# A change to a kernel

A Trainium2 kernel in raw Bass. Each change is traced through the code before it is run; then its result is given, and at the end why.

## The inputs

From the reference program:

~~~python
D_MODEL = 1024
BATCH = 1
SEQ = 256
DEPTH = 2
GRID_W = 64
CTX_LEN = 256
N_MIXERS = 2
N_POOL_LAYERS = (DEPTH + 1) // 2
N_DELTA_LAYERS = DEPTH // 2
NORM_EPS = 1e-6
POOL_WINDOWS = (2, 4, 8, 16)
N_POOL_GROUPS = 4
POOL_GROUP = D_MODEL // N_POOL_GROUPS
DN_HEADS = 8
DN_HEAD_DIM = D_MODEL // DN_HEADS
DN_CONV = 5
DN_CHUNK = 64
PEER_HEADS = 8
PEER_KEY_DIM = 256
PEER_N_KEYS = 128
PEER_N_EXPERTS = PEER_N_KEYS ** 2
PEER_TOPK = 16
PEER_BLOCK = 128
kernel_name = "hybrid_pool_deltanet_peer_dit"
_drawn_inputs = setup_inputs
def setup_inputs(seed: int = 0) -> dict:
    key = jax.random.key(seed)
    ks = jax.random.split(key, 24)
    D = D_MODEL
    f32 = jnp.float32
    nrm = lambda k, shape, s: jax.random.normal(k, shape, f32) * s
    dt = jnp.exp(jax.random.uniform(ks[13], (N_DELTA_LAYERS, 2, DN_HEADS), f32,
                                    minval=float(np.log(1e-3)), maxval=float(np.log(1e-1))))
    return {
        "x": nrm(ks[0], (BATCH, SEQ, D), 1.0),
        "c": nrm(ks[1], (BATCH, D), 1.0),
        "ctx": nrm(ks[2], (BATCH, CTX_LEN, D), 1.0),
        "c_ctx": nrm(ks[3], (D,), 1.0),
        "mod_w": nrm(ks[4], (DEPTH, D, 6 * D), 0.5 * D ** -0.5),
        "mod_b": nrm(ks[5], (DEPTH, 6 * D), 0.02),
        "norm1_g": 1.0 + nrm(ks[6], (DEPTH, D), 0.02),
        "norm2_g": 1.0 + nrm(ks[7], (DEPTH, D), 0.02),
        "pool_w": nrm(ks[8], (N_POOL_LAYERS, N_POOL_GROUPS, POOL_GROUP, POOL_GROUP), POOL_GROUP ** -0.5),
        "pool_scale": 1.0 + nrm(ks[9], (N_POOL_LAYERS, D), 0.1),
        "dn_w_in": nrm(ks[10], (N_DELTA_LAYERS, D, 4 * D + 4 * DN_HEADS), D ** -0.5),
        "dn_conv_w": nrm(ks[11], (N_DELTA_LAYERS, DN_CONV, 3 * D), DN_CONV ** -0.5),
        "dn_a_log": jnp.log(jax.random.uniform(ks[12], (N_DELTA_LAYERS, 2, DN_HEADS), f32, minval=1.0, maxval=16.0)),
        "dn_dt_bias": dt + jnp.log(-jnp.expm1(-dt)),
        "dn_norm_g": 1.0 + nrm(ks[14], (N_DELTA_LAYERS, DN_HEAD_DIM), 0.02),
        "dn_w_out": nrm(ks[15], (N_DELTA_LAYERS, D, D), D ** -0.5),
        "peer_wq": nrm(ks[16], (DEPTH, D, PEER_HEADS * PEER_KEY_DIM), D ** -0.5),
        "peer_keys": nrm(ks[17], (DEPTH, PEER_HEADS, 2, PEER_N_KEYS, PEER_KEY_DIM // 2), (PEER_KEY_DIM // 2) ** -0.5),
        "peer_u": nrm(ks[18], (DEPTH, PEER_N_EXPERTS, D), D ** -0.5),
        "peer_v": nrm(ks[19], (DEPTH, PEER_N_EXPERTS, D), 0.5),
        "final_g": 1.0 + nrm(ks[20], (D,), 0.02),
    }
def setup_inputs(seed=0):
    import zlib
    import numpy as np
    out = dict(_drawn_inputs(seed))
    spreads = {}
    factors = {'ctx': 3.055,
     'c_ctx': 4.378,
     'norm1_g': 4.146,
     'norm2_g': 3.287,
     'dn_norm_g': 8.0,
     'final_g': 2.952}
    for name, (base, spread) in spreads.items():
        noise = np.random.default_rng([zlib.crc32(name.encode()), seed]).standard_normal(out[name].shape)
        drawn = base * np.exp(spread * noise) if base else spread * noise
        out[name] = __import__('jax').numpy.asarray(drawn.astype(out[name].dtype))
    for name, factor in factors.items():
        out[name] = (out[name] * factor).astype(out[name].dtype)
    return out
~~~

## The kernel

This version passes the check below. Parts that the changes do not touch are left out, as marked.

~~~python
from contextlib import ExitStack
import numpy as np
import concourse.bass as bass
import concourse.mybir as mybir
F32 = mybir.dt.float32
F32R = mybir.dt.float32r
BF16 = mybir.dt.bfloat16
U32 = mybir.dt.uint32
ACT = mybir.ActivationFunctionType
ALU = mybir.AluOpType
AX = mybir.AxisListType
P = 128
D = 1024
NC = D // P
T = 256
# ... lines 16 to 22 left out
NKEYS = 128
NT = T // P
NQ = 2 * HEADS
NE = NKEYS
# ... lines 27 to 33 left out
OCTET, QUAD = 8, 4
N_OCT = T // OCTET
ACT_GATED = 3
RING = 4
AHEAD = 2
# ... lines 39 to 50 left out
def build(nc, a, out):
    ctx = ExitStack()
    with ctx:
# ... lines 54 to 57 left out
        buf = sb("buf", [P, NE, T])
# ... lines 59 to 70 left out
        cols = sb("cols", [P, 5])
        eps, one, eps_q, inv_d, w_q = (cols[:, i:i + 1] for i in range(5))
        table = sb("table", [P, 10])
        gated1 = sb("gated1", [P, 16, P])
        iota_b = sb("iota_b", [P, P], BF16)
        fin_g2 = sb("fin_g2", [P, NC])
        mark = sb("mark", [P, 16])
# ... lines 78 to 158 left out
        masks = gated1[:, :, :].rearrange("p a b -> p (a b)")
# ... lines 160 to 171 left out
        keys = region(80, (NQ, NKEYS))
# ... lines 173 to 175 left out
        qT = region(96, (NQ, T))
        ytok = region(8, (NT, D))
# ... lines 178 to 185 left out
        pS_pair = ctx.enter_context(nc.psum_tensor("pS", [P, 2, 512], F32))
        pG_pair = ctx.enter_context(nc.psum_tensor("pG", [P, 2, 512], F32))
        pS = [pS_pair[:, i] for i in range(2)]
        pG = [pG_pair[:, i] for i in range(2)]
        banks = [pS[0], pS[1], pG[0], pG[1]]
        def by_head(bank):
            return bank.rearrange("p (h i) -> p h i", h=HEADS)
        ones_mean = inv_d[:, :].to_broadcast([P, P])
        q_weight = w_q[:, :].to_broadcast([P, P])
        raw_in = [sem(f"raw_in{i}") for i in range(RING)]
        hi_ready = sem("hi_ready")
        lo_ready = sem("lo_ready")
        block_done = sem("block_done")
        evacuated = sem("evacuated")
# ... lines 200 to 238 left out
        picksT = sem("picksT")
        e_masked = sem("e_masked")
        e_first = sem("e_first")
        parts_ready = sem("parts_ready")
        first_ready = sem("first_ready")
        rows_gated = sem("rows_gated")
        onehot = sem("onehot")
        gates_mm = sem("gates_mm")
        gated = sem("gated")
        w_hi = sem("w_hi")
        w_lo = sem("w_lo")
        res_in = sem("res_in")
        h_in = sem("h_in")
        out_done = sem("out_done")
        fin_ready = sem("fin_ready")
        y_tok = sem("y_tok")
        y_chan = sem("y_chan")
        def halves(v, *shape):
# ... lines 257 to 266 stand in the diff
        def mod_slot(j):
            if j < RING:
                return raw[j][:, :, :].rearrange("p c e -> p (c e)").rearrange("p (c e) -> p c e", c=2)
            return region(44 + 4 * j, (2, GRP))
        def gate_mod_slot(j):
            return gate_mod[:, j]
        def gate_grp0(g):
            return FRONT_GRP + sum(GATE_GRP[:g])
# ... lines 275 to 280 stand in the diff
        c_in = sem("c_in")
        ab_mm = sem("ab_mm")
        tap_first = sem("tap_first")
        silu_c = sem("silu_c")
        l2_sq = sem("l2_sq")
        l2_mm = sem("l2_mm")
        gl_x = sem("gl_x")
        gl_e = sem("gl_e")
        gl_done = sem("gl_done")
        logs_in = sem("logs_in")
        beta_in = sem("beta_in")
        tabs_built = sem("tabs_built")
# ... lines 293 to 341 left out
        E2 = 2 * (NQ + NE)
        E3 = E2 + NKV + NIN + NC
        class Chain:
# ... lines 345 to 351 left out
            def link(self, ins):
                self.mark(ins)
                self.wait()
            def mark(self, ins):
                self.n += 1
                ins.then_inc(self.s, 1)
            def wait(self):
                self.eng.wait_ge(self.s, self.n if self.base is None else self.i * self.per + self.n)
        @block.sync
        def _(sp):
# ... lines 362 to 382 left out
            def stream(k0, d0, n_blocks):
                with sp.Fori(0, n_blocks // RING) as n:
                    for j in range(RING):
                        sp.wait_ge(lo_ready, RING * n + (k0 + j + 1))
                        sp.dma_start(raw[j][:, :, :], a["blocks"][bass.ds(RING * n + (d0 + j), 1)]
                                     .rearrange("o p c e -> p (o c) e")).then_inc(raw_in[j], 16)
            def stream_peer(g, k0, d0):
                stream(k0, d0, NQ + NE)
                for j in range(RING):
                    if j == AHEAD:
                        sp.wait_ge(block_done, RING + k0 + NQ + NE)
# ... lines 394 to 397 left out
                        sp.wait_ge(gates_mm, N_OCT * (g + 1))
                    sp.wait_ge(lo_ready, k0 + NQ + NE + j + 1)
                    sp.dma_start(raw[j][:, :, :], a["blocks"][d0 + NQ + NE + j]).then_inc(raw_in[j], 16)
                stream(k0 + NQ + NE + RING, d0 + NQ + NE + RING, NE - RING)
# ... lines 402 to 413 left out
        def _(act):
# ... lines 415 to 427 left out
            def norm_root(k):
# ... lines 429 to 431 left out
                s.activation(norm_std[k] if k < 4 else std_c if k == 4 else std, pG[1 if k < 3 else 0][:, 0:T], ACT.Sqrt,
                             bias=eps[:, :]).then_inc(std_ready, 1)
            def split_hi(n, k0, j):
                k = RING * n + (k0 + j) if n is not None else k0 + j
                slot = (k0 + j) % RING
                rounds = (k0 + j) // RING + 1
                act.wait_ge(raw_in[slot], (n + rounds) * 16 if n is not None else 16 * rounds)
                act.wait_ge(block_done, k + 1)
                s.copy(hi[slot][:, :, :], raw[slot][:, :, :]).then_inc(hi_ready, 1)
# ... lines 441 to 443 left out
            def peer(g, k0, e0, last):
                preload(ACT.Gelu)
                def q_blocks(b0, nb):
                    with act.Fori(0, nb // RING) as n:
                        for j in range(RING):
                            split_hi(n, k0 + b0, j + AHEAD)
                            act.wait_ge(block_done, RING * n + (k0 + b0 + j + 1 + RING))
                            s.copy(qT[:, bass.ds(RING * n + (b0 + j), 1), :], pS[j % 2][:, 0:T].unsqueeze(1)).then_inc(evacuated, 1)
                if g < 2:
# ... lines 453 to 459 left out
                    q_blocks(2 * RING, NQ - 2 * RING)
                    preload(ACT.Gelu)
                else:
                    q_blocks(0, NQ)
                def u_blocks(b0, nb):
                    with act.Fori(0, nb // RING) as n:
                        for j in range(RING):
                            split_hi(n, k0 + NQ + b0, j + AHEAD)
                            act.wait_ge(block_done, RING * n + (k0 + NQ + b0 + j + 1 + RING))
                            s.activation(buf[:, bass.ds(RING * n + (b0 + j), 1), :], pS[j % 2][:, 0:T].unsqueeze(1), ACT.Gelu).then_inc(evacuated, 1)
                act.wait_ge(spilled, (32, 48, 64)[g])
                u_blocks(0, U_ROUTE)
# ... lines 472 to 478 stand in the diff
                        tok = 16 * n + (8 * o + t) if n is not None else 8 * o + t
                        for q in range(3):
                            i = s.activation(hots[o % 2][:, 1 + q, t, :], first_rows[:, o % 2, t, :], ACT.Copy, scale=picks[q][:, bass.ds(tok, 1)])
                    i.then_inc(rows_gated, 1)
                def gate_rows_at(n, o):
                    act.wait_ge(first_ready, OCTET * n + (N_OCT * g + o + 1))
                    for t in range(OCTET - ACT_GATED, OCTET):
                        for q in range(3):
                            i = s.activation(hots[o % 2][:, 1 + q, t, :], first_rows[:, o % 2, t, :], ACT.Copy,
                                             scale=picks[q][:, bass.ds(OCTET * OCTET * n + (OCTET * o + t), 1)])
                    i.then_inc(rows_gated, 1)
                def mod_row(n, i, h):
                    done = (gate_grp0(g) + i) * RING + RING + MOD_RING
                    cols = 4 * (gate_grp0(g) + i) + 2 * h
                    act.wait_ge(mod_done, RING * 2 * n + done if n is not None else done)
# ... lines 494 to 502 stand in the diff
                            gate_rows_at(n, o)
                            if o % 2:
                                mod_row(n, o // RING - 1, o % RING // 2)
                    for o in range(RING + 2 * OCTET, N_OCT):
                        gate_rows(None, o)
# ... lines 508 to 516 stand in the diff
                    for j in range(RING):
                        b = RING * n + (b0 + j) if n is not None else b0 + j
                        act.wait_ge(block_done, b + (kv + 1))
                        s.copy(w_h(j), buf[:, bass.ds(b, 1), :] if n is not None else buf[:, b:b + 1, :]).then_inc(w_hi, 1)
                        if not (peel and j + AHEAD >= RING):
                            split_hi(n, kv + b0, j + AHEAD)
                nl = NE // RING - (1 if last else 0)
                with act.Fori(0, nl) as n:
                    v_body(n, 0, False)
                if last:
                    v_body(None, NE - RING, True)
                act.wait_ge(block_done, RING + kv + NE)
# ... lines 529 to 531 left out
            def init():
                for j in range(AHEAD):
                    split_hi(None, 0, j)
            def mod_parts(*groups):
                for c in (RING * m + j for m in groups for j in range(RING)):
                    act.wait_ge(mod_in[c % MOD_RING], 16 * (c // MOD_RING + 1))
                    if c >= RING:
                        act.wait_ge(mod_done, MOD_RING + c - RING + 1)
                    s.copy(hi[c % RING][:, :, :].rearrange("p c e -> p (c e)"), mod_slot(c % MOD_RING).rearrange("p c e -> p (c e)")).then_inc(mod_hi, 1)
            def mod_rows(*groups):
                for m in groups:
                    act.wait_ge(mod_done, m * RING + RING + MOD_RING)
                    s.copy(row[m % 2], pS[m % 2][0:4, :]).then_inc(row_ready, 1)
# ... lines 545 to 551 left out
            mod_parts(0, 1)
# ... lines 553 to 555 left out
            mod_parts(2)
            mod_rows(1)
            norm_root(0)
            mod_parts(3)
            mod_rows(2, 3)
            mod_parts(4)
            to_sbuf(0, 0, 1, 2, 3)
            act.wait_ge(tokens_in[1], 16)
            s.activation(norm_sq[1], res[0], ACT.Square).then_inc(squares, 1)
            mod_parts(5)
            mod_rows(4)
            mod_parts(6)
            mod_rows(5)
            norm_root(1)
            mod_parts(7)
            mod_rows(6)
            for f in range(2):
                act.wait_ge(res_ready, f + 1)
                i = s.activation(norm_sq[2][:, 4 * f:4 * f + 4], res[1][:, 4 * f:4 * f + 4], ACT.Square)
            i.then_inc(squares, 1)
# ... lines 576 to 587 stand in the diff
                act.wait_ge(chunks_ready, 4 + 2 * f + 2)
                s.copy(h_hi[:, 4 * f:4 * f + 4, :], nrm[:, 4 * f:4 * f + 4, :]).then_inc(h_hi_ready, 1)
            init()
            peer(0, 0, 0, False)
            act.wait_ge(h_in, 16)
            h_high(hn)
            peer(1, L0, NQ + NE, False)
            def s_evac(k0, e0, nb, f):
                with act.Fori(0, nb // RING) as n:
                    for j in range(RING):
                        split_hi(n, k0, j + AHEAD)
                        act.wait_ge(block_done, RING * n + (k0 + j + 1 + RING))
                        f(n, j)
            def conv_blocks(k0, e0, w0, dst, nb, after=(None, None)):
                def centre(n, i):
                    for j in range(RING):
                        b = k0 + RING * i + j
                        split_hi(n, k0 + RING * i, j + AHEAD)
                        act.wait_ge(block_done, RING * n + (b + 1 + RING))
                        s.activation(dst[:, bass.ds(RING * n + (RING * i + j), 1), :], pY[:, j, 0:T].unsqueeze(1), ACT.Copy,
                                     scale=cw[:, 2, bass.ds(RING * n + (w0 + RING * i + j), 1)]).then_inc(tap_first, 1)
                def gate(n, i):
                    act.wait_ge(evacuated, RING * n + (2 + e0 + RING * i + RING))
# ... lines 611 to 618 left out
                with act.Fori(0, nb // RING - 2) as n:
# ... lines 620 to 622 left out
            def to_z(n, j):
                s.activation(zs[:, bass.ds(RING * n + j, 1), :], pS[j % 2][:, 0:T].unsqueeze(1), ACT.Silu).then_inc(evacuated, 1)
# ... lines 625 to 633 left out
            def decay_logs():
# ... lines 635 to 638 left out
                s.activation(gtmp, gtmp, ACT.Ln, bias=one[:, :]).then_inc(gl_e, 1)
# ... lines 640 to 644 left out
            s.activation(logs, pG[1][:, P:P + 32].rearrange("p (a h) -> p a h", a=4), ACT.Ln, bias=eps[:, :], scale=float(D)).then_inc(logs_in, 1)
# ... lines 646 to 648 left out
            def prepare(b, ph):
# ... lines 650 to 668 left out
                for d in range(2):
                    s.copy(EE[:, HEADS * d:HEADS * d + HEADS, 1, :], by_head(pG[d])).then_inc(et_sb, 1)
# ... lines 671 to 691 left out
            for j in range(RING):
                split_hi(None, KD + kz, j + AHEAD)
                act.wait_ge(block_done, KD + kz + j + 1 + RING)
                s.activation(zs[:, RING + j:RING + j + 1, :], pY[:, 3, 0:T].unsqueeze(1), ACT.Silu).then_inc(evacuated, 1)
# ... lines 696 to 712 left out
            for j in range(NC):
                split_hi(None, KD + NKV + NIN, j + AHEAD)
# ... lines 715 to 731 left out
        def _(ve):
# ... lines 733 to 736 left out
            v.memset(inv_d[:, :], 1.0 / D).then_inc(ready, 1)
            v.memset(mark[:, 13:14], 0.0).then_inc(lo_ready, RING)
# ... lines 739 to 754 left out
            def front_norm(k, sub, which):
# ... lines 756 to 761 left out
                v.memset(mark[:, 2:3], 0.0).then_inc(normed, 1)
            def norm_x(part):
# ... lines 764 to 768 left out
                else:
# ... lines 770 to 772 left out
                    if part == 5:
                        ins.then_inc(normed, 1)
            def norm_ctx(part):
                if part == 0:
                    ve.wait_ge(std_ready, 5)
                    link(v.reciprocal(inv_c, std_c))
                elif part == 1:
                    link(v.tensor_tensor(hn_c, res[1], inv_c.unsqueeze(1).to_broadcast([P, NC, T]), ALU.mult))
                else:
                    for c in (2 * part - 4, 2 * part - 3):
                        ins = v.tensor_scalar(nrm_c[:, c, :], hn_c[:, c, :], mods[:, 1, NC + c, 1:2], mods[:, 1, c, 1:2], ALU.mult, ALU.add)
                    if part == 5:
                        ins.then_inc(normed, 1)
            def norm(k, x, layer, sub, which):
                ve.wait_ge(std_ready, k + 1)
                link(v.reciprocal(inv_std, std))
                link(v.tensor_tensor(hn, x, inv_std.unsqueeze(1).to_broadcast([P, NC, T]), ALU.mult))
# ... lines 790 to 798 left out
            def y_moved(c):
                return (pS, pG)[c // 4][c // 2 % 2][:, (c % 2) * T:(c % 2) * T + T]
# ... lines 801 to 808 left out
            def mod_rest(*groups):
                for c in (RING * m + j for m in groups for j in range(RING)):
                    ve.wait_ge(mod_hi, c + 1)
                    v.tensor_tensor(lo[c % RING][:, :, :].rearrange("p c e -> p (c e)"), mod_slot(c % MOD_RING).rearrange("p c e -> p (c e)"),
                                    hi[c % RING][:, :, :].bitcast(F32).rearrange("p c e -> p (c e)"), ALU.subtract).then_inc(mod_lo, 1)
            ve.wait_ge(c_hi, 1)
            cs = small[:, 128:128 + 2 * NC].rearrange("p (c b) -> p c b", b=2)
            v.tensor_tensor(c_parts[:, :, 2:4], cs, c_parts[:, :, 0:2].bitcast(F32), ALU.subtract).then_inc(c_lo, 1)
# ... lines 817 to 828 left out
            link(v.tensor_tensor(gate, gate, pool_scale.unsqueeze(2).to_broadcast([P, NC, 2]), ALU.mult))
# ... lines 830 to 833 left out
            v.memset(mark[:, 3:4], 0.0).then_inc(x_hat, 1)
# ... lines 835 to 841 left out
            def split_lo(n, k0, j):
                k = RING * n + (k0 + j) if n is not None else k0 + j
                slot = (k0 + j) % RING
                ve.wait_ge(hi_ready, k + 1)
                v.tensor_tensor(lo[slot][:, :, :], raw[slot][:, :, :], hi[slot][:, :, :].bitcast(F32), ALU.subtract).then_inc(lo_ready, 1)
            def link_max(ins):
                link(ins)
                v.memset(mark[:, 0:1], 0.0)
            def route_unit(u, n, part):
# ... lines 851 to 860 left out
                if part == 0:
# ... lines 862 to 864 left out
                elif part == 1:
# ... lines 866 to 871 left out
                elif part == 2:
                    for hf in range(2):
                        v.max_index(idx[:, 16 * hf + 8:16 * hf + 16], a[hf][1], half(without, hf))
                    for lo_, hi_, nb in RECTS:
                        o = cand[:, OFF[lo_]:OFF[lo_] + (hi_ - lo_) * nb].rearrange("p (a b) -> p a b", b=nb)
                        i = v.tensor_tensor(o, val[:, lo_:hi_].unsqueeze(2).to_broadcast([P, hi_ - lo_, nb]),
                                            val[:, 16:16 + nb].unsqueeze(1).to_broadcast([P, hi_ - lo_, nb]), ALU.add)
                    link_max(i)
                    link_max(v.max(a0, cand[:, 0:NCAND]))
                else:
# ... lines 882 to 885 left out
                    v.tensor_copy(top[0][:, bass.ds(n, 1), :], best.unsqueeze(1))
                    link(v.tensor_copy(top_idx[:, bass.ds(n, 1), :], idx.unsqueeze(1)))
            UNIT_LINKS = 2 + 2 + 2 + 4
            def peer(g, k0, e0, last):
                kq, ku = k0, k0 + NQ
                nq = 2 * RING if g < 2 else NQ
                with ve.Fori(0, nq // RING) as n:
                    for j in range(RING):
                        split_lo(n, kq, j + AHEAD)
                for i in range(nq, NQ):
                    split_lo(None, kq, i + AHEAD)
# ... lines 897 to 906 left out
                with ve.Fori(0, 2 * HEADS) as n:
                    ch.loop(n, UNIT_LINKS)
                    for j in range(RING):
                        split_lo(n, ku, j + AHEAD)
                        route_unit(rt, n, j)
                    ch.end(2 * HEADS)
                b = RING * 2 * HEADS
                steps = post_steps()
                for i, st in enumerate(steps):
                    st(g)
                    split_lo(None, ku + b, i + AHEAD)
                b += len(steps)
                while b % RING:
# ... lines 920 to 966 stand in the diff
                    ve.wait_ge(mods_T, 4 * gate_grp0(g + 1))
                    if g == 0:
                        mods_add(0, 5 * NC, 6 * NC, pY[:, 2, 0:16])
                        mods_add(1, 0, 20, pY[:, 2, 16:56])
                    else:
                        mods_add(1, 20, 6 * NC, pY[:, 2, 0:56])
                kv = k0 + NQ + NE
                def v_body(n, b0, peel):
                    for j in range(RING):
                        b = RING * n + (b0 + j) if n is not None else b0 + j
                        ve.wait_ge(w_hi, b + (NE * g + 1))
                        v.tensor_tensor(h_lo[:, j:j + 1, :], buf[:, bass.ds(b, 1), :] if n is not None else buf[:, b:b + 1, :],
                                        h_hi[:, j:j + 1, :].bitcast(F32), ALU.subtract).then_inc(w_lo, 1)
                        if not (peel and j + AHEAD >= RING):
                            split_lo(n, kv + b0, j + AHEAD)
                nl = NE // RING - (1 if last else 0)
                with ve.Fori(0, nl) as n:
                    v_body(n, 0, False)
                if last:
                    v_body(None, NE - RING, True)
# ... lines 987 to 989 left out
                ve.wait_ge(block_done, RING + kv + NE)
                v.tensor_copy(ytok[:, 1, :], pY[:, 2:4, :].rearrange("p a b -> p (a b)")).then_inc(y_tok, 1)
            def post_steps():
# ... lines 993 to 1001 left out
                def softmax_in(g):
                    link(v.tensor_copy(g16, val[:, :, 0]))
                    v.tensor_tensor(val, val, g16.unsqueeze(2).to_broadcast([P, 16, TOPK]), ALU.subtract).then_inc(exp_in, 1)
                    link(v.tensor_scalar(A3, pos, -(OFF[TAIL] - 1.0), 0.0, ALU.add, ALU.max))
                    link(v.tensor_tensor(B3, pos, A3, ALU.subtract))
                def off_a(m):
                    def f(g):
# ... lines 1009 to 1012 left out
                        link(v.tensor_tensor(B3, B3, step3, ALU.subtract))
                    return f
                def gather(which, tile, part):
# ... lines 1016 to 1019 left out
                    def f(g):
                        if part == 0:
                            link(v.tensor_tensor(hot.rearrange("p h k a -> p (h k) a"), pick.unsqueeze(2).to_broadcast([P, P, TOPK]),
                                                 io.unsqueeze(1).to_broadcast([P, P, TOPK]), ALU.is_equal))
                        elif part == 1:
                            link(v.tensor_tensor(hotm, hot, lst.unsqueeze(2).to_broadcast([P, HEADS, TOPK, TOPK]), ALU.mult))
# ... lines 1026 to 1029 left out
                def softmax_out(g):
# ... lines 1031 to 1033 left out
                    link(v.tensor_tensor(val, val, g16r.unsqueeze(2).to_broadcast([P, 16, TOPK]), ALU.mult))
                def done(g):
                    v.tensor_copy(picks[0], gi1)
                    v.tensor_copy(picks[1], gi2)
                    v.tensor_copy(picks[2], val.rearrange("p u k -> p (u k)")).then_inc(picks_ready, 1)
                return ([softmax_in] + [off_a(m) for m in range(1, TAIL + 1)] +
                        [gather(which, tile, part) for which in range(2) for tile in range(NT) for part in range(3)] +
                        [softmax_out, done])
            def h_low(k, src):
                for q in range(2):
                    c = slice(4 * q, 4 * q + 4)
                    ve.wait_ge(h_hi_ready, 2 * k + q + 1)
                    ins = v.tensor_tensor(h_lo[:, c, :], src[:, c, :], h_hi[:, c, :].bitcast(F32), ALU.subtract)
                ins.then_inc(h_split, 1)
            h_low(0, nrm)
            v.memset(mark[:, 7:8], 0.0).then_inc(normed, 1)
            for j in range(AHEAD):
                split_lo(None, 0, j)
# ... lines 1052 to 1057 left out
            peer(1, L0, NQ + NE, False)
# ... lines 1059 to 1062 left out
            def conv_section(c0, w0, dst, nb):
                with ve.Fori(0, nb // RING) as n:
                    ch.loop(n, RING * 3)
                    for j in range(RING):
                        ve.wait_ge(tap_first, RING * n + (c0 + j + 1))
                        for i in (0, 1, 3, 4):
                            t0, t1 = max(0, 2 - i), min(T, T + 2 - i)
                            o = dst[:, bass.ds(RING * n + j, 1), t0:t1].rearrange("p o t -> p (o t)")
                            ins = v.scalar_tensor_tensor(o, pY[:, j, t0 + i - 2:t1 + i - 2], cw[:, i, bass.ds(RING * n + (w0 + j), 1)],
# ... lines 1072 to 1074 left out
                        ins.then_inc(evacuated, 1)
                    ch.end(nb // RING)
            ve.wait_ge(consts2_in, 16 * 7)
            v.memset(one[:, :], 1.0)
# ... lines 1079 to 1085 left out
            rows = lambda i: ab_c[:, i:i + 1, :].to_broadcast([P, 4, 4 * HEADS])
            link(v.tensor_tensor(glog, pG[1][:, 0:P].rearrange("p (a b) -> p a b", a=4), rows(0), ALU.mult))
# ... lines 1088 to 1104 left out
            v.memset(mark[:, 5:6], 0.0).then_inc(gl_done, 1)
# ... lines 1106 to 1125 left out
            def scan_vn(b, st, q):
# ... lines 1127 to 1129 left out
                v.tensor_tensor(x, x, pS[q].rearrange("p (h t) -> p h t", h=4), ALU.subtract).then_inc(vn, 1)
# ... lines 1131 to 1146 left out
            def prepare(b, ph):
# ... lines 1148 to 1163 left out
                v.tensor_tensor(tb[:, :, 1], sm[:, :, 1], bt, ALU.subtract).then_inc(tabs, 1)
# ... lines 1165 to 1215 left out
            def levels(b, ph):
# ... lines 1217 to 1219 left out
                for lv in range(5):
                    for gi, (d, q) in enumerate(GROUPS):
# ... lines 1222 to 1225 left out
                        v.tensor_tensor(X[:, g:g + 4, :], four(banks[gi]), chunk_mask(C_LEV + 2 * lv + d).to_broadcast([P, 4, CH]), ALU.mult).then_inc(x_ready, 1)
# ... lines 1227 to 1249 left out
            ve.wait_ge(evacuated, E3 + 2 - NC)
# ... lines 1251 to 1259 left out
            ve.wait_ge(lo_ready, KD + NKV + NIN + AHEAD + RING)
# ... lines 1261 to 1263 left out
            for j in range(NC):
                split_lo(None, KD + NKV + NIN, j + AHEAD)
                ve.wait_ge(block_done, KD + NKV + NIN + j + 1 + RING)
                x = res[0][:, j, :]
                v.scalar_tensor_tensor(x, pS[j % 2][:, 0:T], gate1[:, j:j + 1], x, ALU.mult, ALU.add).then_inc(evacuated, 1)
                ve.wait_ge(evacuated, E3 - NC + 2 + j + 1)
                v.memset(mark[:, 6:7], 0.0).then_inc(y_res, 1)
# ... lines 1271 to 1275 left out
            for f in range(2):
                c = slice(4 * f, 4 * f + 4)
                v.tensor_tensor(nrm[:, c, :], hn[:, c, :], inv_std.unsqueeze(1).to_broadcast([P, 4, T]), ALU.mult).then_inc(normed, 1)
            for f in range(2):
                ve.wait_ge(h_hi_ready, 2 * 5 + f + 1)
                for c in range(4 * f, 4 * f + 4):
                    ins = v.scalar_tensor_tensor(h_lo[:, c, :], nrm[:, c, :], mods[:, 1, 3 * NC + c, 0:1], h_hi[:, c, :].bitcast(F32),
# ... lines 1283 to 1295 left out
            for f in range(2):
                c = slice(4 * f, 4 * f + 4)
                v.tensor_tensor(nrm[:, c, :], hn[:, c, :], inv_std.unsqueeze(1).to_broadcast([P, 4, T]), ALU.mult).then_inc(normed, 1)
        @block.gpsimd
        def _(pool):
# ... lines 1301 to 1316 left out
            pool.wait_ge(block_done, RING + NQ + NE + 100)
            pool.dma_start(hn, a["x_h"]).then_inc(h_in, 16)
            pool.wait_ge(block_done, RING + NQ + NE + 124)
# ... lines 1320 to 1325 left out
            pool.wait_ge(block_done, RING + L0 + NQ + NE + 40)
            pool.dma_start(h_ctx, a["x_h"]).then_inc(c_in, 16)
            pool.dma_start(res[0], a["x_res"]).then_inc(res_in, 16)
            pool.wait_ge(block_done, RING + L0 + NQ + NE + 100)
# ... lines 1330 to 1332 left out
            pool.wait_ge(lo_ready, KD + AHEAD + RING)
            def lo_blocks(k, nb):
                with pool.Fori(0, nb // RING) as n:
                    for j in range(RING):
                        slot = (j + AHEAD) % RING
                        pool.wait_ge(hi_ready, RING * n + (k + j + AHEAD + 1))
                        g_.tensor_tensor(lo[slot][:, :, :], raw[slot][:, :, :], hi[slot][:, :, :].bitcast(F32), ALU.subtract).then_inc(lo_ready, 1)
            lo_blocks(KD, NKV + NIN - RING)
            for b, (ph, tiles) in enumerate(BODIES):
                if ph:
                    for d in range(2):
                        pool.wait_ge(er, 2 * (b - 2) + d + 1)
                        cols = conv_x[:, 0:HEADS, tiles[d] * P:(tiles[d] + 1) * P].rearrange("p h (c i) -> p c h i", c=2)
                        for cc in range(2):
                            i = g_.tensor_tensor(QG[b][:, d, cc], QG[b][:, d, cc], cols[:, cc], ALU.mult)
# ... lines 1348 to 1352 left out
                for d in range(2):
                    i = g_.tensor_tensor(KG[:, d], KT[:, tiles[d]], ex[:, b % 2, d, 1].unsqueeze(2).to_broadcast([P, HEADS, P]), ALU.mult)
# ... lines 1355 to 1360 left out
            pool.wait_ge(block_done, RING + K2 + NQ + NE + 40)
            pool.dma_start(res[0], a["x_res"]).then_inc(res_in, 16)
        @block.tensor
        def _(pe):
# ... lines 1365 to 1368 left out
            t_.matmul(pS[0][:, 0:2], ones_mean, inv_d[:, :].to_broadcast([P, 2]), start=True, stop=True).then_inc(mod_done, MOD_RING)
            def rows_of(w, half):
                return w[:, :, :].rearrange("p c e -> p (c e)")[:, half * 512:(half + 1) * 512]
            def products(*groups):
                for m in groups:
                    if m >= 2:
                        pe.wait_ge(row_ready, m - 1)
                    for j in range(RING):
                        pe.wait_ge(mod_lo, RING * m + j + 1)
                        for c in range(2):
                            for p, part in enumerate((hi[j], lo[j])):
                                mm = t_.matmul(pS[m % 2][0:4, :], c_parts[:, 2 * j + c, :], rows_of(part, c),
                                               start=(j == 0 and c == 0 and p == 0), stop=(j == RING - 1 and c == 1 and p == 1))
                        mm.then_inc(mod_done, 1)
            def to_channels(*groups):
                for m in groups:
# ... lines 1385 to 1387 left out
                    for q in range(GRP // P):
                        t_.matmul(pG[0][:, 8 * m + 2 * q:8 * m + 2 * q + 2], row[m % 2][:, q * P:(q + 1) * P], both_parts,
                                  start=True, stop=True, skip_group_check=True).then_inc(mods_T, 1)
            def norm(k):
# ... lines 1392 to 1395 left out
                for c in range(NC):
                    mm = t_.matmul(pG[1 if k < 3 else 0][:, 0:T], ones_mean, (norm_sq[k] if k < 4 else sq_c if k == 4 else sq)[:, c, :],
# ... lines 1398 to 1439 left out
            t_.matmul(pS[0][:, 0:2], ones_mean, inv_d[:, :].to_broadcast([P, 2]), start=True, stop=True).then_inc(block_done, RING)
            t_.matmul(pS[0][:, 0:2], ones_mean, inv_d[:, :].to_broadcast([P, 2]), start=True, stop=True).then_inc(evacuated, 2)
            def s_block(n, k0, e0, j, out, banks):
                slot = (k0 + j) % RING
                pe.wait_ge(lo_ready, RING * n + (k0 + j + 1 + RING) if n is not None else k0 + j + 1 + RING)
                pe.wait_ge(evacuated, RING * n + (e0 + j + 3 - banks) if n is not None else e0 + j + 3 - banks)
# ... lines 1446 to 1449 left out
                mm.then_inc(block_done, 1)
                return mm
            def conv_blocks(k, e, nb):
                with pe.Fori(0, nb // RING) as n:
                    for j in range(RING):
                        s_block(n, k, e, j, pY[:, j, 0:T], RING)
            def s_blocks(k, e, nb):
                with pe.Fori(0, nb // RING) as n:
                    for j in range(RING):
                        s_block(n, k, e, j, pS[j % 2][:, 0:T], 2)
            def peer(g, k0, e0, last):
                pe.wait_ge(h_split, (1, 2, 6)[g])
                if g < 2:
                    s_blocks(k0, e0, 2 * RING)
                    norm(3 + g)
                    s_blocks(k0 + 2 * RING, e0 + 2 * RING, NQ - 2 * RING)
                else:
                    s_blocks(k0, e0, NQ)
                pe.wait_ge(evacuated, 2 + e0 + NQ)
                pe.wait_ge(keys_in, 16 * (g + 1))
                if g == 1:
                    pe.wait_ge(fin_ready, 1)
                for r in range(NT):
                    if r:
                        pe.wait_ge(scores_read, NT * g + r)
                    for q in range(NQ):
# ... lines 1476 to 1487 stand in the diff
                    pe.wait_ge(rows_gated, done)
                    if n is not None:
                        pe.wait_ge(gated, 2 * n + (N_OCT * g + o - 1))
                    for t in range(OCTET):
                        for q in range(3):
                            mm = t_.matmul(bank_pair[o % 2][:, t // QUAD, (t % QUAD) * P:(t % QUAD + 1) * P], hots[o % 2][:, 0, t, :],
                                           hots[o % 2][:, 1 + q, t, :], start=(q == 0), stop=(q == 2), skip_group_check=True)
                    mm.then_inc(gates_mm, 1)
                def gate_octet(n, o):
                    done = OCTET * n + (N_OCT * g + o + 1) if n is not None else N_OCT * g + o + 1
                    pe.wait_ge(onehot, done)
                    pe.wait_ge(rows_gated, done)
                    if o >= 2:
                        pe.wait_ge(gated, OCTET * n + (N_OCT * g + o - 1) if n is not None else N_OCT * g + o - 1)
                    for t in range(OCTET):
                        for q in range(3):
                            mm = t_.matmul(bank_pair[o % 2][:, t // QUAD, (t % QUAD) * P:(t % QUAD + 1) * P], hots[o % 2][:, 0, t, :],
                                           hots[o % 2][:, 1 + q, t, :], start=(q == 0), stop=(q == 2), skip_group_check=True)
                    mm.then_inc(gates_mm, 1)
                def mod_chunk(n, o):
                    m, j = gate_grp0(g) + o // RING, o % RING
                    rounds = m - FRONT_GRP + FRONT_GRP // 2 + 1
                    if j == 0 and o >= 2 * RING:
                        rows = FRONT_GRP + 2 * (m - 1 - FRONT_GRP)
                        pe.wait_ge(row_ready, 4 * n + rows if n is not None else rows)
                    pe.wait_ge(mod_in[j], 32 * n + 16 * rounds if n is not None else 16 * rounds)
# ... lines 1514 to 1517 left out
                def mod_columns(n, i, h):
                    rows = FRONT_GRP + 2 * (gate_grp0(g) + i - FRONT_GRP) + h + 1
                    pe.wait_ge(row_ready, 4 * n + rows if n is not None else rows)
                    for q in range(2):
                        col = 16 * n + (8 * i + 4 * h + 2 * q) if n is not None else 8 * i + 4 * h + 2 * q
# ... lines 1523 to 1528 left out
                pe.wait_ge(evacuated, 2 + e0 + NQ + NE)
                gate_octet(None, 1)
                if grp:
# ... lines 1532 to 1535 left out
                    with pe.Fori(0, 2) as n:
                        for o in range(RING, RING + OCTET):
# ... lines 1538 to 1541 left out
                    for o in range(RING + 2 * OCTET, N_OCT):
# ... lines 1543 to 1548 left out
                else:
                    with pe.Fori(0, N_OCT // 2 - 1) as n:
                        for o in range(2):
                            gate_matmuls(n, o + 2)
                kv = k0 + NQ + NE
                def v_block(n, b0, j, first, lastb):
                    slot = (kv + j) % RING
                    pe.wait_ge(lo_ready, (RING * n + (kv + b0 + j + 1 + RING)) if n is not None else kv + b0 + j + 1 + RING)
                    pe.wait_ge(w_lo, (RING * n + (NE * g + b0 + j + 1)) if n is not None else NE * g + b0 + j + 1)
# ... lines 1558 to 1565 left out
                    mm.then_inc(block_done, 1)
                for j in range(RING):
                    v_block(None, 0, j, j == 0, False)
                with pe.Fori(0, NE // RING - 1) as n:
# ... lines 1570 to 1572 left out
                for c in range(NC):
                    for r in range(NT):
                        bank = (pS, pG)[c // 4][c // 2 % 2] if g == 1 else pY[:, c // 2]
# ... lines 1576 to 1583 left out
            peer(1, L0, NQ + NE, False)
            def ab_project(k):
                for r in range(NT):
                    for c in range(NC):
                        mm = t_.matmul(pG[1][:, (2 * k + r) * 32:(2 * k + r + 1) * 32], (nrm if k else h_ctx)[:, c, r * P:(r + 1) * P], w_ab[:, c, :],
# ... lines 1589 to 1600 left out
            s_blocks(KD + NKV + 3 * HEADS, E2 + NKV + 3 * HEADS, RING)
            pe.wait_ge(l2_sq, 2)
            for i in range(4):
                for h in range(HEADS):
                    mm = t_.matmul(pG[1][:, P + HEADS * i + h:P + HEADS * i + h + 1], k_sq[i // 2][:, h, (i % 2) * P:(i % 2 + 1) * P], inv_d[:, :],
# ... lines 1606 to 1615 left out
            def scan_ws(b, st, q):
# ... lines 1617 to 1620 left out
                for hh in range(4):
                    for d in range(2):
                        cc, r = half(st, d)
                        mm = mm1(pS[q][r, P * hh:P * hh + P], WT[:, cc, d, 4 * q + hh, :], state[d][:, 4 * q + hh, :])
# ... lines 1625 to 1655 left out
            def prepare(b, ph, tiles):
# ... lines 1657 to 1681 left out
                for d in range(2):
                    kx, cols = inner(b, d)
# ... lines 1684 to 1698 left out
                if ph:
                    pe.wait_ge(b_ready, b + 1)
                    for d in range(2):
                        kx, cols = inner(b, d)
# ... lines 1703 to 1793 left out
            pe.wait_ge(evacuated, E3 + 2 - NC)
# ... lines 1795 to 1882 left out
~~~

## The check

Each version is built for the chip and then run in the instruction-level simulator with its race detector on. The run must end, and the outputs must be finite and agree with the reference within bounds. A version can fail by a data race, a semaphore race, a deadlock, NaN or inf, wrong values, a read of memory that it has not written, or a refusal by the build. The simulator fills memory that was never written with NaN and refuses most reads of bytes that still belong to an earlier tile. The race detector takes semaphore waits and drains, with what follows from them, as order. Queue order serves between TensorE's matmuls and transposes, except in the row-tile case below; on another engine it does not order a compute instruction's write after an earlier compute instruction's read, whatever the distance. It also counts as data races, when nothing orders them, two engines on one PSUM bank and 32-partition quadrant, reads included; two matmuls from different row tiles of one tiling mode into one bank and quadrant; and two Pool instructions in which different Q7 cores both read or both write the same 16 partitions, the cores being counted from each operand's start partition. A wait on an engine's compute instruction covers its earlier compute instructions. Most reads of SBUF or PSUM bytes last written under another tensor's name are refused, padding included.

## Change 1, to the kernel above

~~~diff
--- before.py
+++ after.py
@@ -257,10 +257,10 @@
             names = "abcd"[:len(shape)]
             return v.bitcast(BF16).rearrange(f"p ({' '.join(names)}) -> p {' '.join(names)}", **dict(zip(names[1:], shape[1:])))
         raw_flat = raw_all[:, :, :, :].rearrange("p r c e -> p (r c e)")
-        hots = [halves(gated1[:, :, :].rearrange("p a b -> p (a b)"), 4, OCTET, P),
-                halves(raw_flat[:, 2 * D:4 * D], 4, OCTET, P)]
-        first_rows = halves(raw_flat[:, 0:D], 2, OCTET, P)
-        pairs = halves(raw_flat[:, D:2 * D], 4, T, 2)
+        hots = [halves(raw_flat[:, 2 * D:4 * D], 4, OCTET, P), halves(raw_flat[:, 0:2 * D], 4, OCTET, P)]
+        gated_flat = gated1[:, :, :].rearrange("p a b -> p (a b)")
+        first_rows = halves(gated_flat[:, 0:D], 2, OCTET, P)
+        pairs = halves(gated_flat[:, D:2 * D], 4, T, 2)
         i1p, i2p = pairs[:, 0], pairs[:, 1]
         g_pairs = [pairs[:, 2], pairs[:, 3], halves(gT[:, :], T, 2)]
         bank_pair = [pG_pair, pS_pair]
@@ -275,6 +275,7 @@
         picks = [g4[i // 2][:, :, :].rearrange("p b t -> p (b t)")[:, (i % 2) * T:(i % 2 + 1) * T] for i in range(3)]
         g_left = g4[1][:, :, :].rearrange("p b t -> p (b t)")[:, T:2 * T]
         row_g = g_left[0:2]
+        U_PICKS = 100
         U_ROUTE = RING * 2 * HEADS
         NEG = -3.0e38
         consts2_in = sem("consts2_in")
@@ -472,7 +473,7 @@
                 act.wait_ge(exp_in, g + 1)
                 s.activation(top[0], top[0], ACT.Exp).then_inc(exp_done, 1)
                 preload(ACT.Gelu)
-                u_blocks(U_ROUTE, NE - U_ROUTE)
+                u_blocks(U_ROUTE, NE - RING - U_ROUTE)
                 def gate_rows(n, o):
                     act.wait_ge(first_ready, 2 * n + (N_OCT * g + o + 1) if n is not None else N_OCT * g + o + 1)
                     for t in range(OCTET - ACT_GATED, OCTET):
@@ -494,9 +495,18 @@
                     act.wait_ge(mods_T, 8 * n + cols if n is not None else cols)
                     s.copy(row_g, pY[0:2, i % 2, h * T:(h + 1) * T]).then_inc(row_ready, 1)
                 act.wait_ge(parts_ready, g + 1)
+                for j in range(RING):
+                    b = NE - RING + j
+                    split_hi(None, k0 + NQ + NE - RING, j + AHEAD)
+                    act.wait_ge(block_done, k0 + NQ + b + 1 + RING)
+                    s.activation(buf[:, b, :], pS[j % 2][:, 0:T], ACT.Gelu).then_inc(evacuated, 1)
+                    if j == 1:
+                        act.wait_ge(lo_ready, RING + k0 + NQ + NE)
+                        gate_rows(None, 0)
                 grp = GATE_GRP[g]
+                act.wait_ge(lo_ready, RING + k0 + NQ + NE + AHEAD)
                 if grp:
-                    for o in range(RING):
+                    for o in range(1, RING):
                         gate_rows(None, o)
                     with act.Fori(0, 2) as n:
                         for o in range(RING, RING + OCTET):
@@ -508,9 +518,10 @@
                         if o % 2:
                             mod_row(None, o // RING - 1, o % RING // 2)
                 else:
-                    with act.Fori(0, N_OCT // 2) as n:
+                    gate_rows(None, 1)
+                    with act.Fori(0, N_OCT // 2 - 1) as n:
                         for o in range(2):
-                            gate_rows(n, o)
+                            gate_rows(n, o + 2)
                 kv = k0 + NQ + NE
                 act.wait_ge(gated, N_OCT * (g + 1))
                 def v_body(n, b0, peel):
@@ -576,12 +587,12 @@
             mod_parts(8)
             mod_rows(7)
             norm_root(2)
+            mod_parts(9)
             act.wait_ge(x_hat, 1)
             for c in range(NC):
                 i = s.activation(norm_out[1][:, c, :], norm_hn[1][:, c, :], ACT.Identity, bias=mods[:, 0, c, 0:1], scale=mods[:, 0, NC + c, 0:1])
                 if c % 2:
                     i.then_inc(x_chunks, 1)
-            mod_parts(9)
             mod_rows(8, 9)
             for f in range(2):
                 to_sbuf(1, 2 * f, 2 * f + 1)
@@ -920,47 +931,74 @@
                     split_lo(None, ku + b, AHEAD)
                     b += 1
                 assert b <= 88, b
-                with ve.Fori(0, (NE - b) // RING) as n:
-                    for j in range(RING):
-                        split_lo(n, ku + b, j + AHEAD)
-                ve.wait_ge(picksT, g + 1)
-                ve.wait_ge(lo_ready, RING + k0 + NQ + NE + AHEAD)
+                def pick_pairs(part):
+                    if part == 0:
+                        ve.wait_ge(picksT, g + 1)
+                        v.tensor_copy(g_pairs[0], twice(pG[1][:, 0:T]))
+                        link(v.tensor_copy(i1p, twice(pG[0][:, 0:T])))
+                    elif part == 1:
+                        v.tensor_tensor(g_left, pG[1][:, 0:T], g_pairs[0][:, :, 0], ALU.subtract)
+                        link(v.tensor_copy(i2p, twice(pG[0][:, T:2 * T])))
+                    elif part == 2:
+                        v.tensor_copy(g_pairs[1], twice(g_left))
+                        link(v.tensor_copy(picks[0], g_pairs[0][:, :, 0]))
+                    elif part == 3:
+                        link(v.tensor_tensor(picks[2], g_left, g_pairs[1][:, :, 0], ALU.subtract))
+                    elif part == 4:
+                        v.tensor_copy(g_pairs[2], twice(picks[2]))
+                        link(v.tensor_copy(picks[1], g_pairs[1][:, :, 0]))
+                    elif part == 5:
+                        v.memset(mark[:, 4:5], 0.0).then_inc(parts_ready, 1)
+                    else:
+                        first_row(None, part - 6)
                 twice = lambda x: x.unsqueeze(2).to_broadcast([P, T, 2])
-                v.tensor_copy(g_pairs[0], twice(pG[1][:, 0:T]))
-                link(v.tensor_copy(i1p, twice(pG[0][:, 0:T])))
-                v.tensor_tensor(g_left, pG[1][:, 0:T], g_pairs[0][:, :, 0], ALU.subtract)
-                link(v.tensor_copy(i2p, twice(pG[0][:, T:2 * T])))
-                v.tensor_copy(g_pairs[1], twice(g_left))
-                link(v.tensor_copy(picks[0], g_pairs[0][:, :, 0]))
-                link(v.tensor_tensor(picks[2], g_left, g_pairs[1][:, :, 0], ALU.subtract))
-                v.tensor_copy(g_pairs[2], twice(picks[2]))
-                link(v.tensor_copy(picks[1], g_pairs[1][:, :, 0]))
-                v.memset(mark[:, 4:5], 0.0).then_inc(parts_ready, 1)
                 def spread(x, m):
                     return x.rearrange("p t (a b) -> p t a b", b=2)[:, 0:m]
                 def per_token(x, tok, m):
                     return x[:, bass.ds(tok, m), :].unsqueeze(2).to_broadcast([P, m, P // 2, 2])
-                def onehot_rows(n, o):
+                def octet_cols():
+                    return iota_b[:, :].rearrange("p (a b) -> p a b", b=2).unsqueeze(1).to_broadcast([P, OCTET, P // 2, 2])
+                def first_row(n, o):
+                    tok = 16 * n + 8 * o if n is not None else 8 * o
+                    v.tensor_tensor(spread(first_rows[:, o % 2], OCTET), octet_cols(), per_token(i1p, tok, OCTET), ALU.is_equal).then_inc(first_ready, 1)
+                def gate_hots(n, o):
                     tok = 16 * n + 8 * o if n is not None else 8 * o
                     one, two = first_rows[:, o % 2], hots[o % 2]
-                    cols = iota_b[:, :].rearrange("p (a b) -> p a b", b=2).unsqueeze(1).to_broadcast([P, OCTET, P // 2, 2])
-                    v.tensor_tensor(spread(one, OCTET), cols, per_token(i1p, tok, OCTET), ALU.is_equal).then_inc(first_ready, 1)
-                    v.tensor_tensor(spread(two[:, 0], OCTET), cols, per_token(i2p, tok, OCTET), ALU.is_equal)
+                    v.tensor_tensor(spread(two[:, 0], OCTET), octet_cols(), per_token(i2p, tok, OCTET), ALU.is_equal)
                     ve.wait_ge(first_ready, 2 * n + (N_OCT * g + o + 1) if n is not None else N_OCT * g + o + 1)
                     m = OCTET - ACT_GATED
                     for q in range(3):
                         i = v.tensor_tensor(spread(two[:, 1 + q], m), spread(one, m), per_token(g_pairs[q], tok, m), ALU.mult)
                     i.then_inc(onehot, 1)
+                def onehot_rows(n, o):
+                    first_row(n, o)
+                    gate_hots(n, o)
                 def apply_gates(n, o):
                     ve.wait_ge(gates_mm, 2 * n + (N_OCT * g + o + 1) if n is not None else N_OCT * g + o + 1)
                     x = buf[:, :, bass.ds(16 * n + 8 * o, OCTET)] if n is not None else buf[:, :, 8 * o:8 * o + OCTET]
                     v.tensor_tensor(x, x, bank_pair[o % 2][:, :, :].rearrange("p q (t b) -> p b (q t)", b=P), ALU.mult).then_inc(gated, 1)
-                onehot_rows(None, 0)
+                with ve.Fori(0, (U_PICKS + RING - b) // RING) as n:
+                    for j in range(RING):
+                        split_lo(n, ku + b, j + AHEAD)
+                for j in range(2 * RING):
+                    split_lo(None, ku + U_PICKS + RING, j + AHEAD)
+                    pick_pairs(j)
+                b = U_PICKS + 3 * RING
+                with ve.Fori(0, (NE - RING - b) // RING) as n:
+                    for j in range(RING):
+                        split_lo(n, ku + b, j + AHEAD)
+                for j in range(RING):
+                    split_lo(None, ku + NE - RING, j + AHEAD)
+                    if j == 1:
+                        ve.wait_ge(lo_ready, RING + k0 + NQ + NE)
+                        gate_hots(None, 0)
+                ve.wait_ge(lo_ready, RING + k0 + NQ + NE + AHEAD)
+                gate_hots(None, 1)
+                ve.wait_ge(evacuated, e0 + NQ + NE)
                 with ve.Fori(0, N_OCT // 2 - 1) as n:
                     for o in range(2):
-                        onehot_rows(n, o + 1)
                         apply_gates(n, o)
-                onehot_rows(None, N_OCT - 1)
+                        onehot_rows(n, o + 2)
                 apply_gates(None, N_OCT - 2)
                 apply_gates(None, N_OCT - 1)
                 if g < 2:
@@ -1476,12 +1514,14 @@
                         mm = t_.matmul(pY[:, q // 4, (q % 4) * P:(q % 4 + 1) * P], qT[:, q, r * P:(r + 1) * P], keys[:, q, :],
                                        start=True, stop=True, skip_group_check=True)
                     mm.then_inc(scores_done, 1)
-                s_blocks(k0 + NQ, e0 + NQ, NE)
+                s_blocks(k0 + NQ, e0 + NQ, U_PICKS)
                 pe.wait_ge(picks_ready, g + 1)
                 for q, (dst, off) in enumerate([(pG[0], 0), (pG[0], T), (pG[1], 0)]):
                     for r in range(NT):
                         mm = t_.transpose(dst[:, off + r * P:off + (r + 1) * P], picks[q][:, r * P:(r + 1) * P], ident[:, :])
                 mm.then_inc(picksT, 1)
+                s_blocks(k0 + NQ + U_PICKS, e0 + NQ + U_PICKS, NE - U_PICKS)
+                pe.wait_ge(parts_ready, g + 1)
                 def gate_matmuls(n, o):
                     done = 2 * n + (N_OCT * g + o + 1) if n is not None else N_OCT * g + o + 1
                     pe.wait_ge(onehot, done)
~~~

### Trace

1. Hunks in order.
 - Views: `hots[0]` is now `raw_flat[:, 2 * D:4 * D]` (raw slots 2, 3). `hots[1]` is slots 0, 1. `first_rows` and `pairs` move to `gated1`.
 - `U_PICKS = 100` is added.
 - ACT: the `u_blocks` loop stops four blocks short. The last four are unrolled after `parts_ready`, with `gate_rows(None, 0)` inside at `j == 1`. The later gate loops start one or two octets on.
 - ACT front: `mod_parts(9)` moves before `act.wait_ge(x_hat, 1)`.
 - Vector: the pair building is cut into `pick_pairs` parts run among splits of u blocks. `first_row` and `gate_hots` are separated. A wait `ve.wait_ge(evacuated, e0 + NQ + NE)` is added, and the gate loop is reordered.
 - TensorE: the transposes of `picks` into `pG` come after 100 u blocks. The remaining 28 blocks follow, then a `parts_ready` wait.

2. View sizes. A raw slot is D = 1024 fp32. `hots[i]` is 4*8*128 = 4096 bf16 = 2048 fp32 words, which is two slots. `first_rows` is 2*8*128 = 2048 bf16 = D words and `pairs` is 4*256*2 = 2048 bf16 = D words; together they fill `gated1` (16*128 = 2048 words). Shapes close.

3. Are slots 2, 3 free when octet 0 is written? The last u blocks, 126 and 127, sit there. Vector splits them at j = 0 and 1 and then executes `ve.wait_ge(lo_ready, RING + k0 + NQ + NE)`. `lo_ready` starts at RING, so that value means block 127 is split. `split_lo` waited for `hi_ready`, so ACT's read of raw is covered too. ACT has the same wait before `gate_rows(None, 0)`. Slots 0, 1 hold V blocks 0 and 1; both engines wait for `+ AHEAD` before octet 1. The SP stream holds slot 2's reload at `j == AHEAD`, with `sp.wait_ge(gates_mm, N_OCT * (g + 1))` among those lines. The raw side is ordered.

4. Does the picks exchange deadlock? Vector's first loop ends with u block 105 split, since the base U_PICKS + RING = 104 plus AHEAD is the next to come. It then splits 106 and waits for `picksT`. Block 106's `split_hi` needs u block 102 done. TensorE runs blocks 0 to 99, waits for `picks_ready` (incremented before b reached 88), transposes, and goes on to 102 with `lo` already made. `parts_ready` comes at part 5, after the split of 111. ACT waits for it only after evacuating block 123, and 123's splits lie in Vector's loop after part 7, while ACT's `split_hi` of 112 to 125 comes before that wait. No cycle.

5. Pair data. Part 0 writes `g_pairs[0]` and `i1p` and links; part 1 reads them. Parts 2 to 4 also link before each dependent read, and the final link covers `g_pairs[2]`. `parts_ready` covers the Vector reads of `pG` before octet 0's matmuls overwrite that pair. TensorE waits for it after the last u block. Parts 6 and 7 make `first_row` 0 and 1, so `first_ready` reaches N_OCT*g + 2. Closed.

6. Octet counts: N_OCT = 32, 15 trips. n = 0 applies 0, builds 2, applies 1, builds 3. n = 7 applies 14, builds 16, applies 15, builds 17. n = 14 applies 28, builds 30, applies 29, builds 31. Then 30 and 31 are applied. ACT makes 0 and 1 by hand, then 2 to 31 in the ungrouped branch; the grouped one starts at `range(1, RING)`. Rebuilding `first_rows[0]` for octet 2 follows `apply_gates` of octet 0, whose `gates_mm` wait implies ACT's `rows_gated` and Vector's `onehot`. Reuse is ordered.

7. What now orders `apply_gates(0, 0)` after the evacuation of `buf`? It reads and writes `buf[:, :, bass.ds(16 * n + 8 * o, OCTET)]`, so all 128 blocks, columns 0 to 7. ACT writes `buf[:, b, :]` for b = 124 to 127 in the unrolled loop. `gate_rows(None, 0)` is issued at j == 1, before the activations for b = 126 and 127. So `rows_gated` of octet 0, and through it `gates_mm`, covers only b up to 125.

8. Does the new `evacuated` wait cover the rest? TensorE's start matmul gives `.then_inc(evacuated, 2)`, and TensorE waits for `2 + e0 + NQ + NE` to mean all evacuated. For g = 0, NQ = 16 and NE = 128, the full count is 146. Vector waits for `e0 + NQ + NE` = 144, reached when u block 125 is evacuated. Blocks 126 and 127 are outside it. Another Vector wait, `E3 + 2 - NC`, has the base 2 in it.

9. Other covers. Vector's split at j = 2 waits for `hi_ready` of V block 0, issued before activation 126. The split at j = 3 waits for V block 1's `hi_ready`, which ACT issues after activation 126 and before activation 127. So 126 is covered by that later ACT instruction. Step 8 is narrowed to block 127. ACT's order at j = 3 is `split_hi`, a `block_done` wait, then the activation into `buf[:, 127, :]` with `.then_inc(evacuated, 1)`. Only that increment, or one on a later ACT compute instruction, announces it.

10. Does `gates_mm` for octet 0 carry it through TensorE? The printed order is u blocks, `parts_ready`, some left-out lines, `pe.wait_ge(evacuated, 2 + e0 + NQ + NE)`, `gate_octet(None, 1)`. Octet 0's call is not printed. It can only stand in the left-out lines before that wait, since the matmuls after it begin at octet 1. `gate_octet` for o = 0 waits for `onehot` and `rows_gated` alone (the `gated` wait needs o >= 2). TensorE issues u block 127 (`evacuated` through 125 suffices for its bank) and goes on to octet 0. So `gates_mm` = 1 carries no evacuation of 127. The Trainium skill's overview says the engines run in parallel and unsynchronised access to the same memory is a hazard, so ACT's write of `buf[:, 127, 0:8]` and Vector's read and write of it are unordered.

11. In time, octet 0's 24 matmuls may outlast the activation, so values may come out right. The detector goes by waits, and none covers the pair.

12. Remaining places. `mod_parts(9)` before the `x_hat` wait needs group 8's products, which need `row_ready` 8 only from `m - 1` = 7, already given by `mod_rows(7)`. Whether TensorE or Vector puts x-chunk work before group 8 lies in left-out lines. The other uses of `gated1` and `gT` early in the u phase are not printed either. The unrolled activation is an ordinary two-dimensional PSUM-to-SBUF form.

13. Weighing: the raw slots, pairs and counts hold. The added `evacuated` wait is two short of the full count, of which one block, 127, stays uncovered in every peer. This points to a data race on `buf` between ACT's last Gelu evacuation and Vector's first gate product, first met in peer 0. The unseen `mod_parts` ordering is the lesser risk. The forecast is that the race detector refuses it.

Verdict before the run: it fails with a data race (chance of passing: 10 in 100).

### Result

The version failed with a data race.

~~~text
RaceCondition: Single-core race (core 0)
READ(buf) without proper synchronization with prior op WRITE(buf) which is Activation instruction #382, but this READ is only synchronized with Activation instructions through #381.
Prior Instruction I-1245 : ACT Activation wait:S[block_done]>=148 out=[dt.float32@buf_set+32512:[[32768, 128], [1, 256]]] in=[dt.float32@pS_set+512:[[1024, 128], [1, 256]], 0, 1, 0] func=ActivationFunctionType.Gelu  update:S[evacuated]++1
Current Instruction I-4852 : DVE TensorTensor out=[dt.float32@buf_set:R[DVE_tmp_4857][[32768, 128], [256, 128], [1, 8]]] in=[dt.float32@buf_set:R[DVE_tmp_4857][[32768, 128], [256, 128], [1, 8]], dt.float32@pG_set:[[1024, 128], [1, 128], [128, 8]]] op=AluOpType.mult  update:S[gated]++1
~~~

## Trying a fix

Steps 7 to 10 found this fault. The prior Activation's `block_done` >= 148 is 0 + 16 + 127 + 1 + 4, and offset 32512 is 127 * 256: the Gelu for block 127. The current DVE `mult` is `apply_gates`, admitted at `evacuated` 144. The repair is the full count, 2 + e0 + NQ + NE = 146.

~~~diff
--- before.py
+++ after.py
@@ -995,5 +995,5 @@
                 ve.wait_ge(lo_ready, RING + k0 + NQ + NE + AHEAD)
                 gate_hots(None, 1)
-                ve.wait_ge(evacuated, e0 + NQ + NE)
+                ve.wait_ge(evacuated, 2 + e0 + NQ + NE)
                 with ve.Fori(0, N_OCT // 2 - 1) as n:
                     for o in range(2):
~~~

The wait now equals TensorE's printed full count, so block 127's Gelu precedes the first gate product in every peer. ACT needs from Vector before that Gelu only splits and `parts_ready`, all issued earlier, so no deadlock follows. The early front and peer 0's pair building ran before the message, which speaks for them. Left are later gate octets, peers 1 and 2, and uses of `gated1` and `gT` in left-out lines. These weigh less than the closed fault. Chance of passing: 83 in 100.

The patched version passed the check.

The pass confirms that the full count orders block 127's Gelu before the first gate product. The patch cures the fault and gives up only the overlap of that product with the last evacuation. The patched version was not run on a chip. The forecast's "only splits and `parts_ready`" is false: `gate_rows(None, 0)` also waits for `first_ready`, raised in part 6. That too is issued earlier, so no deadlock follows.

## Why change 1 failed

A wait for at least a count by itself covers only the increments that the count needs, with the starting amount of 2 from TensorE's start matmul included. The rule comes from that line of the code and from the message. Before the change ACT made octet 0's rows after its last evacuation, so `rows_gated` and then `gates_mm` carried the whole of `buf` to Vector.

On a chip the same order is missing, and the Trainium skill's "Trainium Architecture — The Big Picture" calls unsynchronised access a real hazard. Octet 0's matmuls likely give the activation time to land; whether values would go wrong is not run.

The trace in hindsight. Steps 7 to 10 decided it and hold.

Step 5 is false in one detail: part 1 reads `g_pairs[0]` but not `i1p`, which `first_row` first reads in part 6. The link in part 0 precedes both reads, so the order it claims holds.

Step 12 is false in "need `row_ready` 8": `pe.wait_ge(row_ready, m - 1)` with m = 8 asks for 7. Each front group raises `row_ready` once, so that value is likely already given by `mod_rows(6)`, group 0's call being in left-out lines, and not first by `mod_rows(7)`. The step's conclusion stands.

Step 10 placed octet 0's matmuls in left-out lines by inference; the reported race fits that placement. Step 12's doubts over x-chunk order and the early uses of `gated1` and `gT` also rested on unseen lines. The patched version keeps those parts, and its pass settles them for the simulator only. Step 13's "in every peer" follows from the code, but the failing run stopped in peer 0, so for the others the race was not seen.

To carry over. When a change adds a wait on a semaphore that some engine pre-increments, add that starting amount and name the last instruction the value covers; here a count two short left exactly one write of `buf` unordered.
